# A change to a kernel

A Trainium2 kernel in Tile. Each change is traced through the code before it is run; then its result is given, and at the end why.

## The inputs

From the reference program:

~~~python
D_MODEL = 1024
BATCH = 1
SEQ = 2048
DEPTH = 1
HG_HEADS = 8
HG_DK = 128
HG_DV = D_MODEL // HG_HEADS
HG_CHUNK = 64
RET_HEADS = 8
RET_DV = D_MODEL // RET_HEADS
RET_DK = RET_DV // 2
RET_CHUNK = 128
ROPE_BASE = 10000.0
EPS = 1e-6
HG_Q = HG_HEADS * HG_DK
HG_V = HG_HEADS * HG_DV
RET_Q = RET_HEADS * RET_DK
RET_V = RET_HEADS * RET_DV
SPLITS = [HG_Q, HG_Q, HG_V, HG_V, RET_Q, RET_Q, RET_V, RET_V, D_MODEL, D_MODEL]
D_IN = sum(SPLITS)
kernel_name = "hybrid_hgrn2_retention_gated_block"
_drawn_inputs = setup_inputs
def setup_inputs(seed: int = 0) -> dict:
    key = jax.random.key(seed)
    ks = jax.random.split(key, 12)
    f32 = jnp.float32
    x = jax.random.normal(ks[0], (BATCH, SEQ, D_MODEL), f32)
    c = jax.random.normal(ks[1], (BATCH, D_MODEL), f32)
    norm_g = 1.0 + 0.05 * jax.random.normal(ks[2], (DEPTH, D_MODEL), f32)
    w_ada = 0.5 * D_MODEL ** -0.5 * jax.random.normal(ks[3], (DEPTH, D_MODEL, 3 * D_MODEL), f32)
    b_ada = 0.02 * jax.random.normal(ks[4], (DEPTH, 3 * D_MODEL), f32)
    w_in = D_MODEL ** -0.5 * jax.random.normal(ks[5], (DEPTH, D_MODEL, D_IN), f32)
    hg_lb_logits = 0.5 * jax.random.normal(ks[6], (DEPTH + 1, HG_Q), f32)
    hg_norm_g = 1.0 + 0.05 * jax.random.normal(ks[7], (DEPTH, HG_V), f32)
    ret_norm_g = 1.0 + 0.05 * jax.random.normal(ks[8], (DEPTH, RET_V), f32)
    w_out = D_MODEL ** -0.5 * jax.random.normal(ks[9], (DEPTH, D_MODEL, D_MODEL), f32)
    final_g = 1.0 + 0.05 * jax.random.normal(ks[10], (D_MODEL,), f32)
    return {"x": x, "c": c, "norm_g": norm_g, "w_ada": w_ada, "b_ada": b_ada,
            "w_in": w_in, "hg_lb_logits": hg_lb_logits, "hg_norm_g": hg_norm_g,
            "ret_norm_g": ret_norm_g, "w_out": w_out, "final_g": final_g}
def setup_inputs(seed=0):
    import zlib
    import numpy as np
    out = dict(_drawn_inputs(seed))
    spreads = {}
    factors = {'norm_g': 4.096, 'b_ada': 3.833, 'hg_lb_logits': 8.0, 'hg_norm_g': 8.0, 'ret_norm_g': 8.0}
    for name, (base, spread) in spreads.items():
        noise = np.random.default_rng([zlib.crc32(name.encode()), seed]).standard_normal(out[name].shape)
        drawn = base * np.exp(spread * noise) if base else spread * noise
        out[name] = __import__('jax').numpy.asarray(drawn.astype(out[name].dtype))
    for name, factor in factors.items():
        out[name] = (out[name] * factor).astype(out[name].dtype)
    return out
~~~

## The kernel

This version passes the check below. Parts that the changes do not touch are left out, as marked.

~~~python
from contextlib import ExitStack, contextmanager
from itertools import chain
import concourse.bass as bass
import concourse.tile as tile
from concourse import mybir
from concourse.masks import make_identity
from concourse._compat import with_exitstack
F32 = mybir.dt.float32
F32R = mybir.dt.float32r
I32 = mybir.dt.int32
U8 = mybir.dt.uint8
AF = mybir.ActivationFunctionType
# ... lines 13 to 16 left out
EPS = 1e-6
D = 1024
L = 2048
P = 128
KT = D // P
H = 8
NP = H // 2
SB = 1024
NSB = L // SB
BLK = 512
NBLK = SB // BLK
CH = SB // P
NQP = 3
# ... lines 30 to 33 left out
GAP = 9.0
NPD = 3
@with_exitstack
def tile_hybrid(ctx: ExitStack, tc: tile.TileContext, a: dict, out: bass.AP):
    nc = tc.nc
    V, S, G = nc.vector, nc.scalar, nc.gpsimd
    class InOrder:
        def __init__(self):
            self.on = False
        def matmul(self, **kw):
            made = nc.tensor.matmul(**kw)
            return tc.keep_in_program_order(made) if self.on else made
        def transpose(self, **kw):
            made = nc.tensor.transpose(**kw)
            return tc.keep_in_program_order(made) if self.on else made
    PE = InOrder()
    cpool = ctx.enter_context(tc.tile_pool(name="cpool", bufs=1))
    hpool = ctx.enter_context(tc.tile_pool(name="hpool", bufs=1))
    wpool = ctx.enter_context(tc.tile_pool(name="wpool", bufs=1))
    upool = ctx.enter_context(tc.tile_pool(name="upool", bufs=1))
    dpool = ctx.enter_context(tc.tile_pool(name="dpool", bufs=1, space=DRAM))
# ... lines 55 to 61 stand in the diff
        t = cpool.tile(shape, dt, name=name, tag=name)
        nc.sync.dma_start(out=t, in_=src)
        return t
    lates = []
    def const_(name, shape, src, dt=F32):
        t = cpool.tile(shape, dt, name=name, tag=name)
        lates.append((t, src))
        return t
    def late_consts():
        m32 = upool.tile([P, 512], I32, name="m32", tag="sg", bufs=3)
        nc.sync.dma_start(out=m32[:, 0:66], in_=a["msk"])
        G.tensor_copy(
            out=msk, in_=m32[:, 0:64].rearrange("p (l t) -> p l t", l=4).unsqueeze(2).broadcast_to([P, 4, 16, 16])
        )
        G.tensor_copy(out=dmsk, in_=m32[:, 64:66].unsqueeze(1).broadcast_to([P, 16, 2]))
        for t, src in lates:
            nc.sync.dma_start(out=t, in_=src)
    ident = cpool.tile([P, P], F32, name="ident", tag="ident")
    make_identity(nc, ident)
    mhalf = cpool.tile([P, 1], F32, name="mhalf", tag="mhalf")
    V.memset(mhalf, -0.5)
    ones = cpool.tile([P, P], F32, name="ones", tag="ones")
    V.memset(ones, 1.0)
    cT = const("cT", [P, KT], a["c_t"])
    lg = const("lg", [P, 2 * H], a["lb_t"])
    def rstd_of(dst, ss, width, n, eps=None):
        if eps is None:
            G.tensor_scalar(out=ss, in0=ss, scalar1=1.0 / n, scalar2=EPS, op0=ALU.mult, op1=ALU.add)
        else:
            V.scalar_tensor_tensor(out=ss, in0=ss, scalar=1.0 / n, in1=eps, op0=ALU.mult, op1=ALU.add)
        G.tensor_tensor(out=dst, in0=ss, in1=mhalf.broadcast_to([P, width]), op=ALU.pow)
    lbt = cpool.tile([P, 4 * H], F32, name="lbt", tag="lbt")
    lb = cpool.tile([P, H], F32, name="lb", tag="lb")
    omlb = cpool.tile([P, H], F32, name="omlb", tag="omlb")
    V.tensor_tensor(out=lbt[:, 0:H], in0=lg[:, 0:H], in1=lg[:, H : 2 * H], op=ALU.max)
    V.tensor_tensor(out=lbt[:, H : 2 * H], in0=lg[:, 0:H], in1=lbt[:, 0:H], op=ALU.subtract)
    V.tensor_tensor(out=lbt[:, 2 * H : 3 * H], in0=lg[:, H : 2 * H], in1=lbt[:, 0:H], op=ALU.subtract)
    S.activation(out=lbt[:, H : 3 * H], in_=lbt[:, H : 3 * H], func=AF.Exp)
    V.tensor_tensor(out=lbt[:, 3 * H : 4 * H], in0=lbt[:, H : 2 * H], in1=lbt[:, 2 * H : 3 * H], op=ALU.add)
    V.reciprocal(lbt[:, 3 * H : 4 * H], lbt[:, 3 * H : 4 * H])
    V.tensor_tensor(out=lb, in0=lbt[:, H : 2 * H], in1=lbt[:, 3 * H : 4 * H], op=ALU.mult)
    V.tensor_scalar(out=omlb, in0=lb, scalar1=-1.0, scalar2=1.0, op0=ALU.mult, op1=ALU.add)
    sc = cpool.tile([P, KT], F32, name="sc", tag="sc")
    S.activation(out=sc, in_=cT, func=AF.Sigmoid)
    V.tensor_tensor(out=sc, in0=sc, in1=cT, op=ALU.mult)
    ng = const("ng", [P, KT], a["ng_t"])
    bad = const("bad", [P, 2 * KT], a["bada_t"])
    V.tensor_scalar(out=bad[:, KT : 2 * KT], in0=bad[:, KT : 2 * KT], scalar1=1.0, scalar2=None, op0=ALU.add)
# ... lines 110 to 115 left out
    def ada_row_of_c():
        scb = hpool.tile([P, D], F32, name="scb", tag="h1", bufs=8)
        dgs = upool.tile([P, 2049], F32, name="dgs", tag="k", bufs=1)
        for i in range(2):
            dg = dgs[:, i * 512 : (i + 1) * 512]
            for k4 in range(4):
                kt = 4 * i + k4
                V.tensor_scalar(
                    out=dg[:, k4 * P : (k4 + 1) * P], in0=ident, scalar1=sc[:, kt : kt + 1], scalar2=None, op0=ALU.mult
                )
            ps = dense_ps(f"scp{i}")
            PE.matmul(out=ps, lhsT=ones, rhs=dg, start=True, stop=True)
            V.tensor_copy(out=scb[:, i * 512 : (i + 1) * 512], in_=ps)
        return scb
    def ada(kt, scb):
        m = cpool.tile([P, 2], F32, name=f"modp{kt}", tag=f"modp{kt}")
        for i in range(2):
            w = was[kt, i]
            V.tensor_tensor_reduce(
                out=w, in0=w, in1=scb, scale=1.0, scalar=bad[:, i * KT + kt : i * KT + kt + 1], op0=ALU.mult, op1=ALU.add,
                accum_out=m[:, i : i + 1],
            )
        V.tensor_tensor(out=m[:, 1:2], in0=m[:, 1:2], in1=ng[:, kt : kt + 1], op=ALU.mult)
        modp[kt], amul[kt] = m[:, 0:1], m[:, 1:2]
    def ada_row(j):
        acc = upool.tile([P, 512], F32, name=f"acc{j}", tag="qk", bufs=2)
        bg_ = upool.tile([P, 512], F32, name=f"gate{j}", tag="tr", bufs=3)
        nc.sync.dma_start(out=bg_, in_=a["bgate"][:, j * 512 : (j + 1) * 512].broadcast_to([P, 512]))
        for k2 in range(KT // 2):
            w = wpool.tile([P, 2, 512], F32, name=f"wg{j}_{k2}", tag="raw", bufs=NRAW)
            nc.sync.dma_start(out=w, in_=a["w_gate"][j, 2 * k2 : 2 * k2 + 2].rearrange("k p n -> p k n"))
            for i in range(2):
                kt = 2 * k2 + i
                if kt == 0:
                    V.tensor_scalar(out=acc, in0=w[:, i, :], scalar1=sc[:, 0:1], scalar2=None, op0=ALU.mult)
                else:
                    V.scalar_tensor_tensor(
# ... lines 153 to 159 stand in the diff
    gate = {}
    msk = cpool.tile([P, 4, 16, 16], U8, name="msk", tag="msk")
    dmsk = cpool.tile([P, 16, 2], U8, name="dmsk", tag="dmsk")
    epsx = const_("epsx", [P, H], a["epsx"])
    zeta = const_("zeta", [P, H], a["zeta"])
    gC = const_("gC", [P, NP], a["gC"])
    af = cpool.tile([P, 16, P], F32, name="af", tag="af")
# ... lines 167 to 182 stand in the diff
    class Background:
        def __init__(self):
            self.lanes = []
            self.side = []
            self.late = []
            self.since = 0.0
            self.beat = 0.0
            self.bursts = 0
            self.now = 0.0
            self.posts = []
            self.hold = None
        def burst(self):
            if self.hold is None:
# ... lines 196 to 198 left out
        def one_burst(self):
            self.bursts += 1
            done, now = False, list(self.lanes)
            while now:
                again = []
                for g in now:
                    try:
                        said = next(g)
                    except StopIteration:
                        self.lanes.remove(g)
# ... lines 209 to 211 left out
                    if said == "mid":
                        again.append(g)
                now = again
# ... lines 215 to 220 left out
        def post(self, wait, fn):
            self.posts.append((self.now + wait, fn))
        def deliver(self, all_=False):
            for x in list(self.posts):
                if all_ or x[0] <= self.now:
# ... lines 226 to 236 left out
        def tick(self, w):
            self.since += w
            self.beat += w
            self.now += w
# ... lines 241 to 244 left out
            if self.since >= GAP:
                if self.burst():
                    self.since = 0.0
        def force(self):
            self.since = 0.0
# ... lines 250 to 255 left out
    bg = Background()
    held = {}
    def take(tag, cap):
        while held.get(tag, 0) >= cap:
            if not bg.force():
                raise RuntimeError(f"no {tag} is freed")
        held[tag] = held.get(tag, 0) + 1
# ... lines 263 to 265 left out
    def load_x(t, nm):
        halves = []
        for i in range(2):
            xt = upool.tile([P, 512], F32, name=f"{nm}{t}_{i}", tag="v", bufs=NV)
            nc.sync.dma_start(out=xt, in_=a["x"][t * P : (t + 1) * P, i * 512 : (i + 1) * 512])
            halves.append(xt)
# ... lines 272 to 275 left out
    def x_rstd(t, xt, nm):
        sq = upool.tile([P, 512], F32, name=f"sq{nm}", tag="sg", bufs=3)
        ss = upool.tile([P, 2], F32, name=f"xss{nm}", tag="ss", bufs=4)
        for i in range(2):
            S.activation(out=sq, in_=xt[i], func=AF.Square, accum_out=ss[:, i : i + 1])
        r = upool.tile([P, 2], F32, name=f"xr{nm}", tag="rr", bufs=4)
        V.tensor_tensor(out=r[:, 0:1], in0=ss[:, 0:1], in1=ss[:, 1:2], op=ALU.add)
# ... lines 283 to 287 left out
    def split_h(b, kt, pre):
        hi, lo = pair_h(f"h{b}_{kt}", b % 2)
        h32 = upool.tile([P, 512], F32, name=f"h32_{b}_{kt}", tag="sg", bufs=3)
        S.activation(out=h32, in_=pre, func=AF.Identity, scale=amul[kt], bias=modp[kt])
        if b == 0:
            S.activation(out=hi, in_=h32, func=AF.Copy)
        else:
            V.tensor_copy(out=hi, in_=h32)
        last = V.tensor_tensor(out=lo, in0=h32, in1=hi, op=ALU.subtract)
        hts[b, kt] = (hi, lo)
        return last
    def first_x(t, xt, r):
        for i in range(2):
            if t < 4:
                last = S.activation(out=xt[i], in_=xt[i], func=AF.Copy, scale=r)
            else:
                last = V.tensor_scalar(out=xt[i], in0=xt[i], scalar1=r, scalar2=None, op0=ALU.mult)
        return last
# ... lines 306 to 312 stand in the diff
                )
            pss.append(ps)
        return pss
    rbs = {}
    def block_r(b):
        rb = upool.tile([P, 512], F32, name=f"rb{b}", tag="qk", bufs=2)
        for t in range(4):
            xt = []
            for i in range(2):
                xt.append(upool.tile([P, 512], F32, name=f"xt{b}_{t}_{i}", tag="tr", bufs=3))
                nc.sync.dma_start(out=xt[i], in_=a["x"][(4 * b + t) * P : (4 * b + t + 1) * P, i * 512 : (i + 1) * 512])
            yield
            yield
            r = x_rstd(t, xt, f"b{b}_{t}")
            dg = upool.tile([P, P], F32, name=f"dgr{b}_{t}", tag="jk", bufs=1)
# ... lines 328 to 334 stand in the diff
    def block_h(b):
        xs = {}
        def load(kt):
            take("v", NV)
            xs[kt] = upool.tile([P, 512], F32, name=f"xT{b}_{kt}", tag="v", bufs=NV)
            nc.sync.dma_start(out=xs[kt], in_=a["x_t"][kt, :, b * BLK : (b + 1) * BLK])
        load(0)
        load(1)
        for kt in range(KT):
            while b not in rbs:
                yield True
            x = xs[kt]
            V.tensor_tensor(out=x, in0=x, in1=rbs[b], op=ALU.mult)
            give("v")
            split_h(b, kt, x)
            if kt + 2 < KT:
                load(kt + 2)
            yield
# ... lines 353 to 364 stand in the diff
        def __init__(self):
            self.pairs = [(g, k2) for g in range(len(wseq)) for k2 in range(KT // 2)]
            self.raws = {}
            self.tiles = {}
            self.nraw = 0
            self.nsplit = 0
            self.nfree = 0
            self.ahead = NRAW
        def load(self, upto):
            while self.nraw < min(upto, len(self.pairs)):
                g, k2 = self.pairs[self.nraw]
                key, src = wseq[g]
                w = wpool.tile([P, 2, 512], F32, name=f"w{key[0]}{g}_{k2}", tag="raw", bufs=NRAW)
# ... lines 378 to 384 left out
        def pump(self, limit=RING):
            while self.nsplit < min(self.nfree + limit, KT * len(wseq)):
                i = self.nsplit
                key = wseq[i // KT][0]
                self.load(i // 2 + 1)
                w = self.raws[i // 2][:, i % 2, :]
                hi = wpool.tile([P, 512], F32R, name=f"wh{key[0]}{i}", tag="whi", bufs=RING)
                lo = wpool.tile([P, 512], F32R, name=f"wl{key[0]}{i}", tag="wlo", bufs=RING)
                S.activation(out=hi, in_=w, func=AF.Copy)
# ... lines 394 to 401 left out
    def mm3(ps, lh, rh, first, last):
        PE.matmul(out=ps, lhsT=lh[0], rhs=rh[0], start=first, stop=False)
        PE.matmul(out=ps, lhsT=lh[0], rhs=rh[1], start=False, stop=False)
        return PE.matmul(out=ps, lhsT=lh[1], rhs=rh[0], start=False, stop=last)
    def group_tok(sb, key, c, nm):
        ps = dense_ps(f"{nm}_{sb * CH + c}")
        for kt in range(KT):
            tok_step(sb, key, c, ps, kt)
        return ps
    def group_two(sb, key, c, nm):
        pss = [dense_ps(f"{nm}_{sb * CH + c + i}") for i in range(2)]
        for kt in range(KT):
# ... lines 414 to 416 left out
    def group_toks(sb, key, nm, c0=0, hook=None):
        for c in range(c0, CH - 2):
            yield c, group_tok(sb, key, c, nm)
        if hook:
            hook()
        yield from zip((CH - 2, CH - 1), group_two(sb, key, CH - 2, nm))
    def tok_step(sb, key, c, ps, kt):
        hh = hts[sb * NBLK + c // 4, kt]
# ... lines 425 to 428 left out
        if c == CH - 1:
            ring.release()
        bg.tick(1.0)
    def group_ch(b, key, j, nm, last=False):
        ps = dense_ps(nm)
        for kt in range(KT):
# ... lines 435 to 442 left out
            if last:
                ring.release()
            bg.tick(1.0)
        return ps
    hdone, rdone = {}, {}
    us = {}
    NU = 2 * NBLK
    def unit_f(h, b, i, psf, f, k):
        sg = upool.tile([P, 512], F32, name=f"sgf{h}_{b}", tag="sg", bufs=3)
        S.activation(out=sg, in_=psf, func=AF.Sigmoid)
        if i == 0:
            V.memset(f[:, :, 512:513], 1.0)
        V.tensor_scalar(
            out=f[:, i, 0:512], in0=sg, scalar1=omlb[:, h : h + 1], scalar2=lb[:, h : h + 1], op0=ALU.mult, op1=ALU.add
        )
        V.tensor_scalar(
            out=k[:, i * 512 : (i + 1) * 512], in0=f[:, i, 0:512], scalar1=-1.0, scalar2=1.0, op0=ALU.mult, op1=ALU.add
        )
    def unit_q(h, b, i, psq, q):
        sg = upool.tile([P, 512], F32, name=f"sgq{h}_{b}", tag="sg", bufs=3)
        S.activation(out=sg, in_=psq, func=AF.Sigmoid)
        V.tensor_tensor(out=q[:, i * 512 : (i + 1) * 512], in0=psq, in1=sg, op=ALU.mult)
    def tree(p, sb, f, k, q):
        nm = f"{p}_{sb}"
        NC = 4 * NU
        f0 = upool.tile([P, NU], F32, name=f"f0{nm}", tag="f0", bufs=2)
        V.tensor_copy(out=f0, in_=f[:, :, 0])
        kk = k[:, 0 : NU * 512]
        k16, q16 = (z.rearrange("p (n t) -> p n t", t=16) for z in (kk, q))
        k16j = kk.rearrange("p (j n t) -> p j n t", j=NU, t=16)
        qk0 = upool.tile([P, 32 * NU], F32, name=f"qk0{nm}", tag="qk0", bufs=1)
        V.tensor_tensor(out=qk0, in0=q16[:, :, 0], in1=k16[:, :, 0], op=ALU.mult)
        V.tensor_tensor(
            out=k16j[:, :, :, 0], in0=k16j[:, :, :, 0], in1=f[:, :, 0:512].rearrange("p j (n t) -> p j n t", t=16)[:, :, :, 1],
            op=ALU.mult,
        )
        for li in range(7):
            m = 1 << li
            yield
# ... lines 482 to 491 stand in the diff
                for c in range(NC):
                    for u in range(4):
                        t0 = c * P + u * 32
                        PE.matmul(
                            out=ps[32 * u : 32 * u + 32, c * 16 : (c + 1) * 16].rearrange("p (n m) -> p n m", m=m),
                            lhsT=k[:, t0 : t0 + 32],
                            rhs=q[:, t0 : t0 + 32].rearrange("p (n two m) -> p n two m", two=2, m=m)[:, :, 1, :],
                            start=True,
                            stop=True,
                        )
            else:
                nr = 64 // m
                for n in range(NC * nr):
                    c, r0 = (n // nr, n % nr * 2 * m) if m < 64 else (n // 2, n % 2 * 64)
                    PE.matmul(
                        out=ps[r0 : r0 + m, c * m : (c + 1) * m], lhsT=km[:, n, 0, :], rhs=qm[:, n, 1, :],
                        start=True, stop=True,
                    )
            nb = 512 // (2 * m)
            t_cur = f[:, :, 1:513] if m == 1 else f[:, :, 0 : 2 * nb]
            tv = t_cur.rearrange("p j (n two) -> p j n two", two=2)
            qv = q.rearrange("p (j n two m) -> p j n two m", j=NU, two=2, m=m)[:, :, :, 1, :]
            kv = kk if m >= 16 else k[:, 1 : NU * 512 + 1]
            kv = kv.rearrange("p (j n two m) -> p j n two m", j=NU, two=2, m=m)[:, :, :, 0, :]
            V.tensor_tensor(out=qv, in0=qv, in1=tv[:, :, :, 0:1].broadcast_to([P, NU, nb, m]), op=ALU.mult)
            V.tensor_tensor(out=kv, in0=kv, in1=tv[:, :, :, 1:2].broadcast_to([P, NU, nb, m]), op=ALU.mult)
            if m < 16:
                k0 = k16j[:, :, :, 0]
                V.tensor_tensor(out=k0, in0=k0, in1=t_cur.rearrange("p j (n t) -> p j n t", n=32)[:, :, :, 1], op=ALU.mult)
            V.tensor_tensor(out=f[:, :, 0:nb], in0=tv[:, :, :, 0], in1=tv[:, :, :, 1], op=ALU.mult)
# ... lines 522 to 528 stand in the diff
                    out=ad.rearrange("p c (n two m) -> p (c n) two m", two=2, m=m)[:, :, 1, :],
                    mask=msk[:, li].rearrange("p c (n m) -> p (c n) m", m=m),
                    data=ps[:, 0 : 16 * NC].rearrange("p (n m) -> p n m", m=m),
                )
            elif m == 64:
                for u in range(2):
                    S.activation(
                        out=af[0:64, u:NC:2, 64:P],
                        in_=ps[64 * u : 64 * u + 64, 0 : 32 * NC].rearrange("p (c t) -> p c t", t=64), func=AF.Copy,
                    )
            else:
                for r0 in range(0, P, 2 * m):
                    S.activation(
                        out=af[r0 : r0 + m, :, r0 + m : r0 + 2 * m],
                        in_=ps[r0 : r0 + m, 0 : NC * m].rearrange("p (c t) -> p c t", t=m), func=AF.Copy,
                    )
            if m == 8:
                for r0 in range(0, P, 32):
                    S.activation(out=af[r0 : r0 + 32, :, r0 : r0 + 32], in_=ad[r0 : r0 + 32], func=AF.Copy)
        tl = upool.tile([P, NC], F32, name=f"tl{nm}", tag="tl", bufs=2)
        V.tensor_copy(out=tl.rearrange("p (j c) -> p j c", j=NU), in_=f[:, :, 0:4])
        ff = f.rearrange("p j t -> p (j t)")[:, 0 : NU * 512]
        placed = kk.rearrange("p (c d) -> p c d", c=NC)
        age = {}
        for bb in range(NBLK):
            V.transpose(out=ff[:, bb * 1024 : (bb + 1) * 1024], in_=kk[:, bb * 1024 : (bb + 1) * 1024])
            dk = dpool.tile([P, 1024], F32, name=f"dk{nm}_{bb}", tag="dk", bufs=2 * NBLK)
            def fetch(bb=bb, dk=dk):
                for j in range(4):
                    nc.sync.dma_start(
                        out=placed[32 * j : 32 * j + 32, 8 * bb : 8 * bb + 8, :].rearrange("r c (i t) -> r c i t", i=4),
                        in_=dk.rearrange("(i r) (c j t) -> j r c i t", i=4, c=8, j=4)[j],
                    )
                age[bb] = bg.now
            def store(bb=bb, dk=dk, fetch=fetch):
                nc.sync.dma_start(out=dk, in_=ff[:, bb * 1024 : (bb + 1) * 1024])
                if bb == NBLK - 1:
                    give("f")
                bg.post(4.0, fetch)
            bg.post(5.0 + 2.0 * bb, store)
        for bb in range(NBLK):
            while bb not in age or bg.now < age[bb] + 6.0:
# ... lines 571 to 586 stand in the diff
        scaled = set()
        def scale(b):
            if b and (p, b) in us and b not in scaled:
                for j in range(2):
                    st = state[2 * p + j]
                    V.tensor_scalar(out=st, in0=st, scalar1=us[p, b][3][:, b % NBLK * 2 + j : b % NBLK * 2 + j + 1], scalar2=None, op0=ALU.mult)
                scaled.add(b)
        for b in range(b0, b0 + NBLK):
            while (p, b) not in us:
                yield True
            if b and b not in scaled:
                scale(b)
                yield
            q, ktok, tl, f0 = us[p, b]
            for cc in range(4):
                gc = 4 * b + cc
                last = gc == L // P - 1
# ... lines 604 to 610 stand in the diff
                    vj = v[:, j * P : (j + 1) * P]
                    if not last:
                        PE.matmul(out=po[:, (2 + j) * P : (3 + j) * P], lhsT=ktok[:, sl], rhs=vj, start=True, stop=True)
                    o = po[:, j * P : (j + 1) * P]
                    PE.matmul(out=o, lhsT=af[:, c16, :], rhs=vj, start=True, stop=gc == 0)
                    if gc:
                        PE.matmul(out=o, lhsT=q[:, sl], rhs=state[2 * p + j], start=False, stop=True)
                if not last:
                    for j in range(2):
                        st, c16 = state[2 * p + j], 8 * (b % NBLK) + 4 * j + cc
                        x = po[:, (2 + j) * P : (3 + j) * P]
                        if gc == 0:
                            V.tensor_copy(out=st, in_=x)
                        else:
# ... lines 625 to 631 stand in the diff
                        give("q")
                        give("k")
                    else:
                        scale(b + 1)
                yield
    turned_qk, rot = {}, {}
    def rotate(p, gc, ps):
        nm = f"{p}_{gc}"
        qk = upool.tile([P, 512], F32, name=f"qk{nm}", tag="qk", bufs=2)
        tr = upool.tile([P, 512], F32, name=f"tr{nm}", tag="tr", bufs=3)
        pv = ps.rearrange("p (g d) -> p g d", d=32)
        for dst, tab in ((qk, rot["cos"]), (tr, rot["sin"])):
            V.tensor_tensor(
                out=dst.rearrange("p (g d) -> p g d", d=32),
                in0=pv,
                in1=tab[:, gc % CH * 32 : (gc % CH + 1) * 32].unsqueeze(1).broadcast_to([P, 16, 32]),
                op=ALU.mult,
            )
        qkv = qk.rearrange("p (g two d) -> p g two d", two=2, d=32)
        qsv = tr.rearrange("p (g two d) -> p g two d", two=2, d=32)
        V.tensor_tensor(out=qkv[:, :, 0, :], in0=qkv[:, :, 0, :], in1=qsv[:, :, 1, :], op=ALU.subtract)
        V.tensor_tensor(out=qkv[:, :, 1, :], in0=qkv[:, :, 1, :], in1=qsv[:, :, 0, :], op=ALU.add)
        V.transpose(out=tr, in_=qk)
        kz = upool.tile([P, 256], F32, name=f"kz{nm}", tag="kz", bufs=3)
        last = V.tensor_tensor(
            out=kz.rearrange("p (w j d) -> p w j d", w=2, j=2),
            in0=qk.rearrange("p (w s j d) -> p w s j d", w=2, s=2, j=2)[:, :, 1],
            in1=zeta[:, 2 * p : 2 * p + 4].rearrange("p (w j) -> p w j", w=2).unsqueeze(3).broadcast_to([P, 2, 2, 64]),
            op=ALU.mult,
        )
        bg.hold = last.ins
        dm = dpool.tile([512, P], F32, name=f"qkT{nm}", tag="qkT", bufs=2 * CH)
        dz = dpool.tile([P, 256], F32, name=f"kz{nm}", tag="kzd", bufs=2 * CH)
        def send():
            for i in range(4):
                nc.sync.dma_start(
                    out=dm[:, 32 * i : 32 * i + 32].rearrange("(j a) t -> a j t", a=32),
                    in_=tr[32 * i : 32 * i + 32].rearrange("a (j t) -> a j t", t=32),
                )
            nc.sync.dma_start(out=dz, in_=kz)
# ... lines 672 to 694 stand in the diff
        while n <= CH:
# ... lines 696 to 731 stand in the diff
    def gates(h, gc, ps):
        nm = f"{h}_{gc}"
        sg = upool.tile([P, 512], F32, name=f"sgg{nm}", tag="sg", bufs=3)
        S.activation(out=sg, in_=ps, func=AF.Sigmoid)
        take("ga", NGA)
        ga = upool.tile([P, 256], F32, name=f"ga{nm}", tag="ga", bufs=NGA)
        V.tensor_tensor(out=ga, in0=ps[:, 0:256], in1=sg[:, 0:256], op=ALU.mult)
        V.tensor_tensor(out=ga, in0=ga, in1=sg[:, 256:512], op=ALU.mult)
        return ga
    def merge(h, gc, ga, v):
        j = h % 2
        if not (hdone.get((h // 2, gc)) and rdone.get((h // 2, gc))):
            return False
        ov = v.rearrange("p (g j e) -> p g j e", g=2, j=2)[:, :, j, :]
        gav = ga.rearrange("p (g e) -> p g e", g=2)
        V.tensor_tensor(out=gav, in0=gav, in1=ov, op=ALU.mult)
        if j == 1:
            give("v")
        V.tensor_tensor(out=ga[:, 0:P], in0=ga[:, 0:P], in1=ga[:, P : 2 * P], op=ALU.add)
        V.transpose(out=ga[:, P : 2 * P], in_=ga[:, 0:P])
        def store():
            for i in range(4):
                t0 = gc * P + 32 * i
                nc.sync.dma_start(
                    out=mT_dram[h, :, t0 : t0 + 32].rearrange("(j a) t -> a j t", a=32),
                    in_=ga[32 * i : 32 * i + 32, P : 2 * P].rearrange("a (j t) -> a j t", t=32),
                )
            give("ga")
        bg.post(3.0, store)
        return True
    def do_pair(sb, p, hook):
        h0 = 2 * p
        vs = []
        def keep_v(c, ps):
            take("v", NV)
# ... lines 767 to 781 stand in the diff
            k = upool.tile([P, NU * 512 + 1], F32, name=f"k{p}_{sb}", tag="k", bufs=1)
            q = upool.tile([P, NU * 512], F32, name=f"q{p}_{sb}", tag="q", bufs=1)
            for bb in range(NBLK):
# ... lines 785 to 814 stand in the diff
                gc = sb * CH + c
                ga = gates(h, gc, ps)
                bg.late.append(lambda h=h, gc=gc, ga=ga, c=c: merge(h, gc, ga, vs[c]))
                bg.merges()
                hook(f"g{j}", c)
    def steps(gen, n):
        for _ in range(n):
            if next(gen, None):
                raise RuntimeError("not ready")
    wod = {}
    def load_wo(nh):
        for k2 in range(KT // 2):
            w = wpool.tile([P, 2, 512], F32, name=f"wr{k2}_{nh}", tag="raw", bufs=NRAW)
            nc.sync.dma_start(out=w, in_=a["w_o"][k2, nh])
            for i in range(2):
                hi, lo = pair_h(f"wo{k2}_{nh}_{i}", nh)
                S.activation(out=hi, in_=w[:, i, :], func=AF.Copy)
                V.tensor_tensor(out=lo, in0=w[:, i, :], in1=hi, op=ALU.subtract)
                wod[2 * k2 + i, nh] = (hi, lo)
            yield
    mts = {}
    def out_m(t):
# ... lines 837 to 841 left out
        for q4 in range(2):
# ... lines 843 to 847 left out
            hi = wpool.tile([P, 512], F32R, name=f"mh{t}_{q4}", tag="whi", bufs=RING)
            lo = wpool.tile([P, 512], F32R, name=f"ml{t}_{q4}", tag="wlo", bufs=RING)
            S.activation(out=hi, in_=mr, func=AF.Copy)
            V.tensor_tensor(out=lo, in0=mr, in1=hi, op=ALU.subtract)
            mts[t].append((hi, lo))
    pro = {}
    def hook(sb, p, g, c):
        if g == "a" and p == 0 and c < 4 and sb:
            if c == 0:
                pro["h"] = block_h(2 * sb + 1)
                while 2 * sb + 1 not in rbs:
                    bg.force()
            steps(pro["h"], 2)
        if g == "g0" and p == NP - 1 and sb + 1 < NSB and c == 0:
            bg.side.append(block_r(2 * sb + 2))
        if g == "g1" and p == NP - 1 and sb + 1 < NSB:
            if c == 0:
                bg.side.append(block_r(2 * sb + 3))
            if c == 3:
                pro["h"] = block_h(2 * sb + 2)
                while 2 * sb + 2 not in rbs:
                    bg.force()
# ... lines 870 to 883 left out
    def behind():
        traced = nc.cur_bb.bb.instructions
        with ExitStack() as order:
            for e in (mybir.EngineType.Activation, mybir.EngineType.DVE, mybir.EngineType.PE, mybir.EngineType.Pool):
# ... lines 888 to 890 left out
            yield
    def startup():
# ... lines 893 to 900 left out
        tr, xn, rn = {}, [], []
# ... lines 902 to 910 left out
        pss.append(small_ps("gv0_3", "o"))
        for kt in range(KT):
# ... lines 913 to 915 left out
            if kt + 3 == KT:
# ... lines 917 to 919 left out
                for t in range(4):
                    xn.append(load_x2(4 + t, "xn", both[t // 2][:, t % 2 * 1024 : t % 2 * 1024 + 1024]))
# ... lines 922 to 946 left out
    for sb in range(NSB):
        for p in range(NP):
            do_pair(sb, p, lambda g, c: hook(sb, p, g, c))
    for _ in pro["a"]:
# ... lines 951 to 954 left out
    for j in range(2):
        t = fgs[:, j * 512 : (j + 1) * 512]
        nc.sync.dma_start(out=t, in_=a["fg"][:, j * 512 : (j + 1) * 512].broadcast_to([P, 512]))
        fg.append(t)
    xts, sss = {}, {}
    def out_half(t, nh):
        if nh == 0:
# ... lines 962 to 964 left out
            sss[t] = upool.tile([P, 2], F32, name=f"oss{t}", tag="ss", bufs=4)
        xt, ss = xts[t], sss[t]
        ps = dense_ps(f"ops{t}_{nh}")
        for kt in range(KT):
# ... lines 969 to 971 left out
            bg.tick(1.0)
        yt = upool.tile([P, 512], F32, name=f"y{t}_{nh}", tag="sg", bufs=3)
        V.tensor_tensor(out=yt, in0=ps, in1=gate[nh], op=ALU.mult)
        V.tensor_tensor(out=xt[nh], in0=xt[nh], in1=yt, op=ALU.add)
        S.activation(out=yt, in_=xt[nh], func=AF.Square, accum_out=ss[:, nh : nh + 1])
        if nh == 0:
            return
        r = upool.tile([P, 2], F32, name=f"or{t}", tag="rr", bufs=4)
        V.tensor_tensor(out=r[:, 0:1], in0=ss[:, 0:1], in1=ss[:, 1:2], op=ALU.add)
        rstd_of(r[:, 0:1], r[:, 0:1], 1, D)
        for i in range(2):
            V.scalar_tensor_tensor(out=xt[i], in0=xt[i], scalar=r[:, 0:1], in1=fg[i], op0=ALU.mult, op1=ALU.mult)
            nc.sync.dma_start(out=out[t * P : (t + 1) * P, i * 512 : (i + 1) * 512], in_=xt[i])
        give("v", 2)
    order = [(t, nh) for nh in range(2) for t in range(3)] + [(t, nh) for t in range(3, L // P) for nh in range(2)]
    for t, nh in order:
        while len(mts) < min(t + 3, L // P):
            if len(mts) == CH:
                bg.drain()
# ... lines 991 to 994 left out
    bg.drain()
def _constants():
# ... lines 997 to 999 left out
    ang = (np.arange(L, dtype=f)[:, None] * inv[None, :]).astype(f).astype(np.float64)
    cos, sin = np.cos(ang).astype(f), np.sin(ang).astype(f)
    cos_t = cos.reshape(16, P, 32).transpose(1, 0, 2).reshape(P, 512)
    sin_t = sin.reshape(16, P, 32).transpose(1, 0, 2).reshape(P, 512)
# ... lines 1004 to 1007 left out
    dT = np.where(rel >= 0, 0.125 / xi[:, :, None], 0.0)
    dT = dT.transpose(1, 0, 2).reshape(P, H * P)
    epsx = (EPS / xi**2).T
# ... lines 1011 to 1014 left out
    for m in (1, 2, 4, 8):
# ... lines 1016 to 1018 left out
        msk.append(((s > a0) & (s <= a0 + m)) | ((s == a0) & (a0 % 16 == 0)))
    msk.append(s == np.array([[0, 16]]))
    c = {"cos": cos_t, "sin": sin_t, "dT": dT, "epsx": epsx, "zeta": zeta, "gC": gC}
# ... lines 1022 to 1024 left out
def _layout(x, c, norm_g, w_ada, b_ada, w_in, hg_lb_logits, hg_norm_g, ret_norm_g, w_out, final_g):
# ... lines 1026 to 1032 left out
    for p in range(NP):
        h = (2 * p, 2 * p + 1)
        wa.append(tiles(np.concatenate([cols(o + P * j, P) for j in h for o in (1024, 0)]), 512))
        wb.append(tiles(np.concatenate([cols(o + 64 * j, 64) for o in (4096, 4608) for j in h]), 256))
        wc.append(tiles(np.concatenate([cols(o + P * j, P) for o in (2048, 5120) for j in h]), 512))
    for j in range(H):
        wd.append(tiles(np.concatenate([cols(o + P * j, P) for o in (3072, 6144, 7168, 8192)]), 512))
# ... lines 1040 to 1043 left out
    d = {
        "x": np.asarray(x)[0],
        "x_t": np.asarray(x)[0].T.reshape(KT, P, L),
# ... lines 1047 to 1053 left out
        "w_a": np.stack(wa),
        "w_b": np.stack(wb),
        "w_c": np.stack(wc),
        "w_d": np.stack(wd),
        "w_o": np.asarray(w_out)[0].reshape(KT // 2, 2, P, 2, 512).transpose(0, 3, 2, 1, 4),
        "gn": np.stack([np.asarray(hg_norm_g).reshape(NP, 2 * P), np.asarray(ret_norm_g).reshape(NP, 2 * P)]),
# ... lines 1060 to 1062 left out
def kernel(**inputs):
# ... lines 1064 to 1073 left out
    out = nc.dram_tensor("out_0_dram", (L, D), _mybir.dt.float32, kind="ExternalOutput").ap()
# ... lines 1075 to 1077 left out
    return r.results[0]["out_0_dram"].reshape(1, L, D)
~~~

## The check

Each version is built for the chip and then run in the instruction-level simulator with its race detector on. The run must end, and the outputs must be finite and agree with the reference within bounds. A version can fail by a data race, a semaphore race, a deadlock, NaN or inf, wrong values, a read of memory that it has not written, or a refusal by the build. The simulator fills memory that was never written with NaN and refuses most reads of bytes that still belong to an earlier tile. Tile gives a tile its slot at its first write; tiles of one tag take their slots in the order in which the code first writes them, while other ready work may be reordered; a deadlock over slots is found when the kernel is built.

## Change 1, to the kernel above

~~~diff
--- before.py
+++ after.py
@@ -55,7 +55,7 @@
     pp = ctx.enter_context(tc.tile_pool(name="pp", bufs=1, space=PSUM))
     def dense_ps(name):
         return pp.tile([P, 512], F32, name=name, tag="pd", bufs=NPD)
-    small = {"o": 3, "sc": 1, "lv": 1}
+    small = {"o": 2, "lv": 1}
     def small_ps(name, tag):
         return pp.tile([P, 512], F32, name=name, tag=tag, bufs=small[tag])
     def const(name, shape, src, dt=F32):
@@ -153,7 +153,7 @@
                         out=acc, in0=w[:, i, :], scalar=sc[:, kt : kt + 1], in1=acc, op0=ALU.mult, op1=ALU.add
                     )
             yield
-        ps = small_ps(f"gps{j}", "sc")
+        ps = small_ps(f"gps{j}", "lv")
         PE.matmul(out=ps, lhsT=ones, rhs=acc, start=True, stop=True)
         V.tensor_tensor(out=bg_, in0=ps, in1=bg_, op=ALU.add)
         gate[j] = bg_
@@ -167,16 +167,6 @@
     G.memset(af, 0.0)
     ad = cpool.tile([P, 16, 32], F32, name="ad", tag="ad")
     G.memset(ad, 0.0)
-    qpads = []
-    for i in range(NQP):
-        t = cpool.tile([P, 256], F32, name=f"qpad{i}", tag=f"qpad{i}")
-        V.memset(t, 0.0)
-        qpads.append(t)
-    kpads = []
-    for i in range(NQP):
-        t = cpool.tile([P, 256], F32, name=f"kpad{i}", tag=f"kpad{i}")
-        V.memset(t, 0.0)
-        kpads.append(t)
     state = [cpool.tile([P, P], F32, name=f"st{h}", tag=f"st{h}") for h in range(H)]
     rstate = [cpool.tile([P, P], F32, name=f"rs{p}", tag=f"rs{p}") for p in range(NP)]
     mT_dram = dpool.tile([H, P, L], F32, name="mT_dram", tag="mT_dram")
@@ -306,7 +296,7 @@
     def first_tr(b, xr, kts):
         pss = []
         for kt in kts:
-            ps = small_ps(f"xps{b}_{kt}", ("sc", "lv")[kt % 2])
+            ps = small_ps(f"xps{b}_{kt}", ("o", "lv")[kt % 2])
             for t in range(4):
                 PE.transpose(
                     out=ps[:, t * P : (t + 1) * P], in_=xr[t][kt // 4][:, (kt % 4) * P : (kt % 4 + 1) * P], identity=ident
@@ -328,7 +318,7 @@
             G.tensor_scalar(out=dg, in0=ident, scalar1=r, scalar2=None, op0=ALU.mult)
             yield
             yield
-            ps = small_ps(f"rb{b}_{t}", "sc")
+            ps = small_ps(f"rb{b}_{t}", "lv")
             PE.matmul(out=ps[:, 0:P], lhsT=ones, rhs=dg, start=True, stop=True)
             S.activation(out=rb[:, t * P : (t + 1) * P], in_=ps[:, 0:P], func=AF.Copy)
         rbs[b] = rb
@@ -353,12 +343,11 @@
     wseq = []
     for sb in range(NSB):
         for p in range(NP):
-            if sb == 0 and p == 0:
-                wseq += [(("c", sb, p), a["w_c"][p]), (("a", sb, p), a["w_a"][p])]
-            else:
-                wseq += [(("a", sb, p), a["w_a"][p]), (("c", sb, p), a["w_c"][p])]
+            made = [(("a", sb, p), a["w_a"][p])]
             if p % 2 == 0:
-                wseq.append((("b", sb, p), a["w_b"][p : p + 2]))
+                made.append((("b", sb, p), a["w_b"][p : p + 2]))
+            made.insert(0 if sb == p == 0 else len(made), (("c", sb, p), a["w_c"][p]))
+            wseq += made
             wseq.append((("d", sb, 2 * p), a["w_d"][2 * p]))
             wseq.append((("d", sb, 2 * p + 1), a["w_d"][2 * p + 1]))
     class Ring:
@@ -482,10 +471,10 @@
             ps = small_ps(f"lv{nm}_{m}", "lv")
             qm, km = (z.rearrange("p (n two m) -> p n two m", two=2, m=m) for z in (q, kk))
             if m == 1:
-                psd = small_ps(f"ld{nm}", "sc")
+                psd = ps[:, 256 : 256 + 2 * NC]
                 for u in range(4):
                     PE.matmul(
-                        out=psd[32 * u : 32 * u + 32, 0 : 2 * NC], lhsT=ones[:, 0:32],
+                        out=psd[32 * u : 32 * u + 32, :], lhsT=ones[:, 0:32],
                         rhs=qk0.rearrange("p (c u w) -> p c u w", u=4, w=2)[:, :, u, :], start=True, stop=True,
                     )
             if m < 16:
@@ -522,7 +511,7 @@
             if m == 1:
                 V.copy_predicated(
                     out=ad.rearrange("p c (w j) -> p c w j", w=2)[:, :, :, 0], mask=dmsk,
-                    data=psd[:, 0 : 2 * NC].rearrange("p (c w) -> p c w", w=2),
+                    data=psd.rearrange("p (c w) -> p c w", w=2),
                 )
             if m < 16:
                 V.copy_predicated(
@@ -571,16 +560,16 @@
                 yield True
             us[p, sb * NBLK + bb] = (q, kk, tl, f0)
             yield
-    def normed(po, v, off, nm, gn, eps=None):
+    def normed(pos, v, off, nm, gn, eps=None):
         ss = upool.tile([P, 2], F32, name=f"ss{nm}", tag="ss", bufs=4)
         rr = upool.tile([P, 2], F32, name=f"rr{nm}", tag="rr", bufs=4)
         junk = upool.tile([P, P], F32, name=f"jk{nm}", tag="jk", bufs=1)
         for i in range(2):
-            S.activation(out=junk, in_=po[:, i * P : (i + 1) * P], func=AF.Square, accum_out=ss[:, i : i + 1])
+            S.activation(out=junk, in_=pos[i], func=AF.Square, accum_out=ss[:, i : i + 1])
         rstd_of(rr, ss, 2, P, eps)
         for i in range(2):
             V.scalar_tensor_tensor(
-                out=v[:, off + i * P : off + (i + 1) * P], in0=po[:, i * P : (i + 1) * P], scalar=rr[:, i : i + 1],
+                out=v[:, off + i * P : off + (i + 1) * P], in0=pos[i], scalar=rr[:, i : i + 1],
                 in1=gn[:, i * P : (i + 1) * P], op0=ALU.mult, op1=ALU.mult,
             )
     def hgrn_out(p, b0, vs, gn):
@@ -604,7 +593,7 @@
                 while gc % CH >= len(vs):
                     yield True
                 v = vs[gc % CH]
-                po = small_ps(f"poh{p}_{gc}", "o")
+                po = small_ps(f"poh{p}_{gc}", "o" if rdone.get((p, b0 // NBLK * CH + CH - 1)) else "lv")
                 for j in range(2):
                     c16 = 8 * (b % NBLK) + 4 * j + cc
                     sl = slice(c16 * P, (c16 + 1) * P)
@@ -625,7 +614,7 @@
                             V.scalar_tensor_tensor(
                                 out=st, in0=st, scalar=tl[:, c16 : c16 + 1], in1=x, op0=ALU.mult, op1=ALU.add
                             )
-                normed(po, v, 0, f"h{p}_{gc}", gn)
+                normed([po[:, j * P : (j + 1) * P] for j in range(2)], v, 0, f"h{p}_{gc}", gn)
                 hdone[p, gc] = True
                 if cc == 3:
                     if b == b0 + NBLK - 1:
@@ -672,23 +661,19 @@
             for w in range(2):
                 turned_qk[p + w, gc] = (dm[256 * w : 256 * w + 256], dz[:, P * w : P * w + P])
         bg.post(4.0, send)
-    def retention(p, sb, vs, gn, dT):
+    def retention(p, sb, vs, gn, dT, go):
         h0 = 2 * p
         g0 = sb * CH
-        kTs, scms, age = {}, {}, {}
+        qks, kzs, scms, age = {}, {}, {}, {}
+        rows = [slice(64 * j, 64 * j + 64) for j in range(2)]
         def fetch(n):
             g = g0 + n
             dm, dz = turned_qk[p, g]
-            kz, qT = kpads[n % NQP], qpads[n % NQP]
-            kTs[n] = upool.tile([P, P], F32, name=f"kT{p}_{g}", tag="kT", bufs=NQP)
+            qks[n] = upool.tile([P, 2, P], F32, name=f"rqk{p}_{g}", tag="rqk", bufs=NQP)
+            kzs[n] = upool.tile([P, P], F32, name=f"rkz{p}_{g}", tag="rkz", bufs=NQP)
             def load():
-                for j in range(2):
-                    r = slice(64 * j, 64 * j + 64)
-                    nc.sync.dma_start(out=qT[r, j * P : (j + 1) * P], in_=dm[r])
-                nc.sync.dma_start(
-                    out=kz.rearrange("p (a b) -> p a b", b=64)[:, 0:4:3, :], in_=dz.rearrange("p (a b) -> p a b", b=64)
-                )
-                nc.sync.dma_start(out=kTs[n], in_=dm[P : 2 * P])
+                nc.sync.dma_start(out=qks[n], in_=dm.rearrange("(s p) t -> p s t", s=2))
+                nc.sync.dma_start(out=kzs[n], in_=dz)
                 age[n] = bg.now
             bg.post(4.0, load)
         n = nf = 0
@@ -696,36 +681,39 @@
             if nf < CH and nf <= n + 1 and (p, g0 + nf) in turned_qk:
                 fetch(nf)
                 nf += 1
-            if n < CH and (n not in age or bg.now < age[n] + 6.0):
+            if not go or n > len(vs) or (n < CH and (n not in age or bg.now < age[n] + 6.0)):
                 yield True
                 continue
+            m, g = n - 1, g0 + n - 1
+            last = g == L // P - 1
+            pt = pp.tile([P, 2, 512], F32, name=f"rt{p}_{g0 + n}", tag="rt", bufs=1)
+            x = pt[:, 0, P : 2 * P]
             if n < CH:
-                pt = small_ps(f"rt{p}_{g0 + n}", "sc")
-                PE.matmul(out=pt[:, 0:256], lhsT=kTs[n], rhs=qpads[n % NQP], start=True, stop=True)
-                scms[n] = upool.tile([P, 256], F32, name=f"scm{p}_{g0 + n}", tag="scm", bufs=2)
-                V.tensor_tensor(out=scms[n], in0=pt[:, 0:256], in1=dT, op=ALU.mult)
+                for j, r in enumerate(rows):
+                    PE.matmul(out=pt[:, j, 0:P], lhsT=qks[n][r, 1, :], rhs=qks[n][r, 0, :], start=True, stop=True)
             if n:
-                m, g = n - 1, g0 + n - 1
-                po = small_ps(f"por{p}_{g}", "o")
-                kz, qT = kpads[m % NQP], qpads[m % NQP]
+                pos = [small_ps(f"por{p}_{g}_{j}", "o")[:, 0:P] for j in range(2)]
                 vb = [vs[m][:, (2 + j) * P : (3 + j) * P] for j in range(2)]
-                x = po[:, 2 * P : 3 * P]
-                last = g == L // P - 1
+                if g:
+                    for j, r in enumerate(rows):
+                        PE.matmul(out=pos[j], lhsT=qks[m][r, 0, :], rhs=rstate[p][r, :], start=True, stop=False)
                 if not last:
-                    for j in range(2):
-                        PE.matmul(out=x, lhsT=kz[:, j * P : (j + 1) * P], rhs=vb[j], start=j == 0, stop=j == 1)
-                for j in range(2):
-                    o = po[:, j * P : (j + 1) * P]
-                    PE.matmul(out=o, lhsT=scms[m][:, j * P : (j + 1) * P], rhs=vb[j], start=True, stop=g == 0)
-                    if g:
-                        PE.matmul(out=o, lhsT=qT[:, j * P : (j + 1) * P], rhs=rstate[p], start=False, stop=True)
+                    for j, r in enumerate(rows):
+                        PE.matmul(out=x[r, :], lhsT=kzs[m][:, r], rhs=vb[j], start=True, stop=True)
+            if n < CH:
+                scms[n] = upool.tile([P, 2, P], F32, name=f"scm{p}_{g0 + n}", tag="scm", bufs=2)
+                V.tensor_tensor(out=scms[n], in0=pt[:, :, 0:P], in1=dT.rearrange("p (j t) -> p j t", j=2), op=ALU.mult)
+            if n:
                 if g == 0:
                     V.tensor_copy(out=rstate[p], in_=x)
                 elif not last:
                     V.scalar_tensor_tensor(
                         out=rstate[p], in0=rstate[p], scalar=gC[:, p : p + 1], in1=x, op0=ALU.mult, op1=ALU.add
                     )
-                normed(po, vs[m], 2 * P, f"r{p}_{g}", gn, epsx[:, h0 : h0 + 2])
+                yield "mid"
+                for j in range(2):
+                    PE.matmul(out=pos[j], lhsT=scms[m][:, j], rhs=vb[j], start=g == 0, stop=True)
+                normed(pos, vs[m], 2 * P, f"r{p}_{g}", gn, epsx[:, h0 : h0 + 2])
                 rdone[p, g] = True
             n += 1
             yield
@@ -767,15 +755,18 @@
             v = upool.tile([P, 512], F32, name=f"v{p}_{sb * CH + c}", tag="v", bufs=NV)
             S.activation(out=v, in_=ps, func=AF.Copy)
             vs.append(v)
-        def start_lanes():
-            gns = [upool.tile([P, 256], F32, name=f"gn{sb}_{p}_{i}", tag=f"gn{i}", bufs=1) for i in range(2)]
-            for i in range(2):
-                nc.sync.dma_start(out=gns[i], in_=a["gn"][i, p : p + 1, :].broadcast_to([P, 256]))
+        go = []
+        def start_ret():
             dT = upool.tile([P, 256], F32, name=f"dT{sb}_{p}", tag="dT", bufs=1)
             nc.sync.dma_start(out=dT, in_=a["dT"][:, h0 * P : (h0 + 2) * P])
-            bg.lanes.insert(0, retention(p, sb, vs, gns[1], dT))
-            bg.lanes.append(hgrn_out(p, sb * NBLK, vs, gns[0]))
-        def do_a():
+            gn = upool.tile([P, 256], F32, name=f"gr{sb}_{p}", tag="gn1", bufs=1)
+            nc.sync.dma_start(out=gn, in_=a["gn"][1, p : p + 1, :].broadcast_to([P, 256]))
+            bg.lanes.insert(0, retention(p, sb, vs, gn, dT, go))
+        def start_hgrn():
+            gn = upool.tile([P, 256], F32, name=f"gh{sb}_{p}", tag="gn0", bufs=1)
+            nc.sync.dma_start(out=gn, in_=a["gn"][0, p : p + 1, :].broadcast_to([P, 256]))
+            bg.lanes.append(hgrn_out(p, sb * NBLK, vs, gn))
+        def do_a(hook_last=None):
             for tag in "fkq":
                 take(tag, 1)
             f = upool.tile([P, NU, 513], F32, name=f"f{p}_{sb}", tag="f", bufs=1)
@@ -785,30 +776,43 @@
                 b = sb * NBLK + bb
                 for j in range(2):
                     h, i = h0 + j, 2 * bb + j
+                    if hook_last and i == 2 * NBLK - 1:
+                        hook_last()
                     unit_f(h, b, i, group_ch(b, ("a", sb, p), 2 * j, f"gf{h}_{b}"), f, k)
                     hook("a", 2 * i)
                     unit_q(h, b, i, group_ch(b, ("a", sb, p), 2 * j + 1, f"gq{h}_{b}", bb == NBLK - 1 and j == 1), q)
                     hook("a", 2 * i + 1)
-            bg.since = GAP - 4.0
-            bg.lanes.append(tree(p, sb, f, k, q))
+            return tree(p, sb, f, k, q)
+        def do_b(hook_last):
+            if p % 2 == 0:
+                for c, ps in group_toks(sb, ("b", sb, p), f"gr{p}", 0, hook_last):
+                    rotate(p, sb * CH + c, ps)
+        def do_c():
+            for c, ps in group_toks(sb, ("c", sb, p), f"gv{p}", len(vs)):
+                keep_v(c, ps)
+        if p == 0:
+            for nm in ("cos", "sin"):
+                rot[nm] = upool.tile([P, 256], F32, name=f"{nm}{sb}", tag=nm, bufs=1)
+                nc.sync.dma_start(out=rot[nm], in_=a[nm][:, sb * 256 : (sb + 1) * 256])
         if sb == 0 and p == 0:
             first = startup()
             PE.on = True
             for c, ps in enumerate(first):
                 keep_v(c, ps)
+            do_c()
+            bg.lanes.append(do_a())
+            bg.since = GAP - 4.0
+            go.append(True)
+            start_hgrn()
+            do_b(start_ret)
         else:
-            do_a()
-        for c, ps in group_toks(sb, ("c", sb, p), f"gv{p}", len(vs), start_lanes if p % 2 else None):
-            keep_v(c, ps)
-        if sb == 0 and p == 0:
-            do_a()
-        if p == 0:
-            for nm in ("cos", "sin"):
-                rot[nm] = upool.tile([P, 256], F32, name=f"{nm}{sb}", tag=nm, bufs=1)
-                nc.sync.dma_start(out=rot[nm], in_=a[nm][:, sb * 256 : (sb + 1) * 256])
-        if p % 2 == 0:
-            for c, ps in group_toks(sb, ("b", sb, p), f"gr{p}", 0, start_lanes):
-                rotate(p, sb * CH + c, ps)
+            made = do_a(start_ret if p % 2 else None)
+            do_b(start_ret)
+            bg.lanes.append(made)
+            start_hgrn()
+            go.append(True)
+            bg.since = GAP - 4.0
+            do_c()
         for j in range(2):
             h = h0 + j
             for c, ps in group_toks(sb, ("d", sb, h), f"gg{h}"):
~~~

### Trace

1. Hunks in order.
- `small` loses tag "sc" and "o" drops from 3 to 2 slots.
- `gps`, `rb` move from "sc" to "lv"; `first_tr` alternates "o" and "lv".
- The zeroed `qpads`, `kpads` go.
- `wseq` is reordered: (c, a, b) for sb=p=0, otherwise (a, b, c).
- `psd` becomes columns 256:256+2·NC of the "lv" tile `ps`.
- `normed` takes a list `pos`.
- `poh` takes "lv" until the retention of the pair is traced to its end, then "o".
- `retention`: new tiles `rqk` [P,2,P], `rkz` [P,P]; a two-bank PSUM tile "rt"; 64-row matmuls; two "o" tiles per trip; a `yield "mid"`.
- `do_pair`: lanes start separately, `go` gate, `do_b`, `do_c`, `rot` loads move up.

2. PSUM count. Before: pd 3 + o 3 + sc 1 + lv 1 = 8. After: pd 3 + o 2 + lv 1 + rt 2 (2 × 512 fp32) = 8 banks, which fits. SBUF loses 6 KiB of pads and 1.5 KiB of `kT`, and gains 3 + 1.5 KiB: a net shrink.

3. `psd`. NU = 4, NC = 16, so `psd` is columns 256:288, and the level matmuls write `c * 16` up to 256. The ranges are disjoint. Every matmul there has `start=True, stop=True`, so cleared bits lose no partial sum; the Trainium skill, "PSUM — Partial Sum Buffer", states that a start clears bits and leaves data. All four quadrants are full 128-row contractions. Closed.

4. Startup slots. The printed `pss.append(small_ps("gv0_3", "o"))` holds one "o" slot until `keep_v` copies it after `startup()` returns. Does `first_tr` now starve? Even kt uses "o", so one other slot remains, which equals the single "sc" slot of before. Each `xps` tile is read by `split_h`, presumably before the next. Most of lines 902 to 946 are left out, so any further "o" holder in startup cannot be counted.

5. Layout of the fetch. `dm` per pair is 256 rows ordered (s, j, d), as `"p (w s j d)"` in `rotate` shows. `"(s p) t -> p s t"` puts q at `[:, 0, :]` and k at `[:, 1, :]`, with head j on partitions 64j:64j+64. One DMA fills the whole tile, and `kzs[n]` is filled whole from `dz`. Nothing unwritten is read. With `nf <= n + 1`, trip n holds fetches n−1, n, n+1: three tiles in NQP = 3 slots. The load for n+1 reuses the slot of n−2, whose last readers were traced in trip n−1.

6. Score matmuls. `out=pt[:, j, 0:P], lhsT=qks[n][r, 1, :], rhs=qks[n][r, 0, :]` gives k-rows by q-columns, as before. Row tile 0 writes bank 0 and row tile 64 writes bank 1. The same page warns that different row tiles must not write one bank at once; these two use different banks. `pos[0]` and `pos[1]` are separate tiles, so the two 64-row state matmuls are apart as well.

7. Do different row tiles meet in one bank elsewhere? Bank 0 of `pt` gets the score j=0 (rows 0:64, columns 0:128), then `x[r, :]` (rows 0:128, columns 128:256). Between them stand score j=1 and, for g > 0, two `pos` matmuls. A 128-row matmul shares rows 0:64 with the score matmul, so it is not a disjoint row tile. The same holds for `pos[j]`, started with 64 rows and closed by `lhsT=scms[m][:, j]` with 128 rows; for `pos[1]` the shared rows are 64:128. Both closing matmuls are traced after the Vector work. The Trainium skill does not say how a change of tiling mode into one bank is judged by the detector, so a small risk stays.

8. Accumulation. Trip n=1, g=0: no start matmul, the closing one has `start=g == 0`, true. Trip n=4, g=3: `start=True, stop=False`, then `start=False, stop=True`, in a bank that no other group uses. Trip n=8 of sb=1, g=15: `x` is neither written nor read. The `pos` matmuls read `rstate[p][r, :]` before the Vector update in trace order, so the old state is used. `x[r, :]` = `kzs[m][:, r]`ᵀ·`vb[j]` fills partitions 64j:64j+64, the same block result the padded form summed. Trip n=0 writes scores only; trip n=8 of sb=0 writes `x` only and reads it whole.

9. Can another lane ask for "o" across `yield "mid"`? Both "o" slots are started before the yield and closed after it. In `one_burst`, the other lanes take one step in between. `hgrn_out` picks "o" only when `rdone` holds for chunk CH−1 of this pair, which is set after the last closing matmuls; before that it takes "lv". `tree` uses "lv". For g=0 `pos` is first written after the yield.

10. Could the previous pair's `hgrn_out` still be taking "o" while this pair's retention is mid-trip? `go` is appended only after `do_a`, whose `take(tag, 1)` for "k" and "q" forces bursts until `give("q")`, `give("k")`, which follow the last `normed` of that `hgrn_out`. So its last "o" tile is fully traced first. The previous retention is done by then in practice: all its `merge` calls need `rdone`, and the gate loop holds `ga` slots until merges go. An overlap of two retentions over "o" would need the earlier one to lag past the next `do_a`; the pacing lines are left out.

11. "lv" sharing. In `tree` the tile is written and read within one step, the `yield` standing before `small_ps`. `poh`, `gps` and `rb` are each written and read with no printed yield between. With `PE.on = True` the PE follows trace order, so each writer waits only on readers traced earlier. No cycle shows.

12. `dT`, `gn1` with bufs=1. `start_ret` now runs earlier, in the last unit of `do_a` or at chunk 6 of `do_b`. The DMA waits for the old tile's readers on the sync queue. If the previous retention still had trips untraced, its release would depend on later loads on that queue. After a full pair of gate groups and most of `do_a`, that is unlikely. `gn0` is loaded after `take` has confirmed the end of the previous `hgrn_out`.

13. `vs` guard. `n > len(vs)` blocks until `vs[n-1]` exists. `hgrn_out` has its own `while gc % CH >= len(vs)`. Retention writes columns 256:512 of `v` after its matmuls read them.

14. Weight order. Consumption is c, a, b, d, d for the first pair; a, b, c, d, d for even p; a, c, d, d for odd p. This matches `wseq`. At sb=1, p=0 the `rot` reload now precedes `do_a`, but the last `rotate` of sb=0 (p=2) is long traced. `af` reuse: `tree` starts only after the previous `hgrn_out` ended. The tree now starts after `do_b`, with `f`, `k`, `q` held by `take`.

15. Forecast. No printed line gives a certain fault. Possible ones, in order: a slot cycle on "o" in the unseen startup, a flagged bank conflict between 64-row and 128-row writes, a cycle over `dT`. The riskiest new access is the pair of open "o" groups across `yield "mid"`, closed by `"o" if rdone.get(...) else "lv"`. A pass is expected.

Verdict before the run: it passes the check (chance of passing: 66 in 100).

### Result

The version deadlocked.

~~~text
DeadlockException: Deadlock detected!
Tile gr1_0_10088 (needed by I-10089, InstDMACopy from kernel.py::763) is waiting for a slot of tag 'gn1' of pool 'upool' (bufs=1); all of that tag's slots are held by gr0_3_7469.
Tile gh1_0_10215 (needed by I-10216, InstDMACopy from kernel.py::767) is waiting for a slot of tag 'gn0' of pool 'upool' (bufs=1); all of that tag's slots are held by gh0_3_7576.
Tile whd137_8806 (needed by I-8808, InstActivation from kernel.py::382) is waiting for a slot of tag 'whi' of pool 'wpool' (bufs=9); all of that tag's slots are held by whd128_7569, whd129_8200, whd130_8212, whd131_8224, whd132_8236, whd133_8246, whd134_8319, whd135_8329, whd136_8341.
Tile wd17_2_8810 (needed by I-8811, InstDMACopy from kernel.py::371) is waiting for a slot of tag 'raw' of pool 'wpool' (bufs=2); all of that tag's slots are held by wd17_0_8250, wd17_1_8333.
Tile xT2_0_9245 (needed by I-9246, InstDMACopy from kernel.py::330) is waiting for a slot of tag 'v' of pool 'upool' (bufs=8); all of that tag's slots are held by v3_0_7613, v3_1_7738, v3_2_7839, v3_3_7961, v3_4_8087, v3_5_8116, v3_6_8345, v3_7_8347.
Tile f1_1_11939 (needed by I-11977, InstMemset from kernel.py::443) is waiting for a slot of tag 'f' of pool 'upool' (bufs=1); all of that tag's slots are held by f0_1_9486.
Tile jkh3_0_8556 (needed by I-8557, InstActivation from kernel.py::568) is waiting for a slot of tag 'jk' of pool 'upool' (bufs=1); all of that tag's slots are held by dgr2_0_8527.
Tile rb2_0_8605 (needed by I-8606, InstMatmult from kernel.py::44) is waiting for a slot of tag 'lv' of pool 'pp' (bufs=1); all of that tag's slots are held by poh3_0_8547.
Tile xt2_2_1_8756 (needed by I-8757, InstDMACopy from kernel.py::313) is waiting for a slot of tag 'tr' of pool 'upool' (bufs=3); all of that tag's slots are held by xt2_1_0_8608, xt2_1_1_8610, xt2_2_0_8754.
[cut]
~~~

## Trying a fix

Three printed lines of the message close a cycle. `jkh3_0` (8556), the `junk` of `normed` in `hgrn_out`, waits for the one "jk" slot, held by `dgr2_0` (8527). Its reader, the `rb2_0` matmul (8606), waits for "lv", held by `poh3_0` (8547). That tile is released only after the Square that writes `jkh3_0`. `block_r` writes `dg`, yields twice and only then takes `ps`; `hgrn_out` steps in between. The change moved both `rb` and the early `poh` to "lv"; before, they took "sc" and "o". The other printed waits are likely consequences; the message is cut. A repair must keep `dg` out of the slot that `poh` needs for its release. No PSUM bank is spare, so a tag of its own in SBUF serves; no other printed `tag="jk"` tile is held across a yield.

~~~diff
--- before.py
+++ after.py
@@ -315,5 +315,5 @@
             yield
             r = x_rstd(t, xt, f"b{b}_{t}")
-            dg = upool.tile([P, P], F32, name=f"dgr{b}_{t}", tag="jk", bufs=1)
+            dg = upool.tile([P, P], F32, name=f"dgr{b}_{t}", tag="dgr", bufs=1)
             G.tensor_scalar(out=dg, in0=ident, scalar1=r, scalar2=None, op0=ALU.mult)
             yield
~~~

With its own slot, `dgr2_0` no longer delays `jkh3_0`; `poh3_0` can be read and released, and the `rb2_0` matmul then gets "lv". The new tag costs 512 bytes per partition, against 3 KiB that the change freed. `dgr2_1` follows the matmul of `rb2_0` in the trace, so the single slot closes no new cycle. What remains is a hidden second fault: an overlap over `gn1` or `dT`, or the 64-row matmuls, which the build has not yet let run. A pass is more likely than not. Chance of passing: 72 in 100.

The patched version passed the check.

The pass bears out the cycle over "jk" and "lv": the one line tested alone cures the deadlock and costs 512 bytes per partition. The change stands whole; no other printed place needs it. The patched version was not run on a chip. "Three printed lines of the message close a cycle" is wrong: two lines do, those of "jk" and "lv", and the code gives the other links. "A repair must keep `dg` out of the slot" is too strict: writing `dg` after the two `yield` lines would also end the hold, though that was not run.

## Why change 1 failed

By the check's rules, a tag's tiles take their slots in the order in which the code first writes them; here the slots of `dgr2_0` and `poh3_0` free after their readers finish. Two one-slot tags can therefore close a cycle when one generator holds the first across a `yield` and then needs the second, while another takes them the other way round. Before the change, `rb` and `poh` had separate PSUM tags, so sharing "jk" did no harm.

On a chip. The build stops while the instructions are being ordered, so no program exists and nothing reaches a chip.

The trace in hindsight. Step 11 went wrong: "so each writer waits only on readers traced earlier. No cycle shows." The printed writes and reads do stand without a yield between, but the inference fails. The step followed the "lv" tiles and never asked what the readers of `poh` need. `normed` prints `junk` with `tag="jk", bufs=1`; `block_r` printed `dg` with the same tag and two `yield` lines before its reader, so `junk` could wait on a reader traced later. `hook` starts `block_r(2 * sb + 2)` at `g == "g0" and p == NP - 1`, while `hgrn_out` of that pair may be live.

Two sentences overlook the first pair: "`start_ret` now runs earlier" in step 12 and "The tree now starts after `do_b`" in step 14. There `start_ret` runs at the same chunk of "b" as `start_lanes` did, and `bg.lanes.append(do_a())` stands before `do_b(start_ret)`. Neither made the deadlock.

The counts in steps 2 and 3 recount correctly. The suspects of step 15 ("o" in the startup, 64-row against 128-row writes, `dT`) stand unchanged in the patched version, which passed, so none of them fails the check.

To carry over. When tags are merged into one whose slots interleaved generators can all hold, list every tile of another limited tag that each holder's readers must write. Then check whether the slots of that tag can be held across a `yield` by a generator that needs the merged tag before the readers of its held tile can run.
